# A change to a kernel

A Trainium2 kernel in Tile. Each change is traced through the code before it is run; then its result is given, and at the end why.

## The inputs

From the reference program:

~~~python
D_MODEL = 1024
BATCH = 1
SEQ = 2048
DEPTH = 1
CTX_LEN = 256
GRID_W = 64
ROPE_THETA = 10000.0
Q_BLOCK = 128
LN_EPS = 1e-5
RMS_EPS = 1e-6
SUBLN_EPS = 1e-5
MLA_HEADS = 8
MLA_NOPE = 64
MLA_ROPE = 32
MLA_V = 64
MLA_Q_LORA = 384
MLA_KV_LORA = 256
MLA_WIDTH = MLA_HEADS * MLA_V
MLA_SCALE = (MLA_NOPE + MLA_ROPE) ** -0.5
DIFF_HEADS = 4
DIFF_HD = 64
DIFF_WIDTH = DIFF_HEADS * 2 * DIFF_HD
DIFF_SCALE = DIFF_HD ** -0.5
IN_SPLITS = (
    MLA_Q_LORA,
    MLA_KV_LORA,
    MLA_ROPE,
    MLA_WIDTH,
    DIFF_WIDTH,
    DIFF_WIDTH,
    DIFF_WIDTH,
    DIFF_WIDTH,
    2 * D_MODEL,
)
N_IN = sum(IN_SPLITS)
IN_OFFSETS = tuple(int(o) for o in np.cumsum(IN_SPLITS)[:-1])
ALPHA = (2 * DEPTH) ** 0.25
BETA = (8 * DEPTH) ** -0.25
kernel_name = "hybrid_mla_diffattn_dit_layer"
_drawn_inputs = setup_inputs
def setup_inputs(seed: int = 0) -> dict:
    key = jax.random.key(seed)
    ks = jax.random.split(key, 20)
    nrm = lambda k, shape, s: jax.random.normal(k, shape, jnp.float32) * s
    L, D = DEPTH, D_MODEL
    return {
        "x": nrm(ks[0], (BATCH, SEQ, D), 1.0),
        "c": nrm(ks[1], (BATCH, D), 1.0),
        "ctx": nrm(ks[2], (BATCH, CTX_LEN, D), 1.0),
        "c_ctx": nrm(ks[3], (D,), 1.0),
        "w_mod": nrm(ks[4], (L, D, 3 * D), 0.5 * D ** -0.5),
        "b_mod": nrm(ks[5], (L, 3 * D), 0.01),
        "w_in": nrm(ks[6], (L, D, N_IN), D ** -0.5),
        "mla_q_norm": 1.0 + nrm(ks[7], (L, MLA_Q_LORA), 0.01),
        "mla_kv_norm": 1.0 + nrm(ks[8], (L, MLA_KV_LORA), 0.01),
        "w_uq": nrm(ks[9], (L, MLA_Q_LORA, MLA_HEADS * (MLA_NOPE + MLA_ROPE)), MLA_Q_LORA ** -0.5),
        "w_ukv": nrm(ks[10], (L, MLA_KV_LORA, MLA_HEADS * (MLA_NOPE + MLA_V)), MLA_KV_LORA ** -0.5),
        "diff_lambda": nrm(ks[11], (L, 4, DIFF_HD), 0.1),
        "diff_subln": 1.0 + nrm(ks[12], (L, 2 * DIFF_HD), 0.01),
        "w_oa": nrm(ks[13], (L, MLA_WIDTH, D), BETA * MLA_WIDTH ** -0.5),
        "w_ob": nrm(ks[14], (L, DIFF_WIDTH, D), BETA * DIFF_WIDTH ** -0.5),
        "w_out": nrm(ks[15], (L, D, D), BETA * D ** -0.5),
        "ln_g": 1.0 + nrm(ks[16], (L, D), 0.01),
        "ln_b": nrm(ks[17], (L, D), 0.01),
    }
def setup_inputs(seed=0):
    import zlib
    import numpy as np
    out = dict(_drawn_inputs(seed))
    spreads = {}
    factors = {'ctx': 8.0,
     'c_ctx': 8.0,
     'b_mod': 8.0,
     'mla_q_norm': 8.0,
     'mla_kv_norm': 8.0,
     'w_uq': 8.0,
     'w_ukv': 6.794,
     'diff_lambda': 8.0,
     'diff_subln': 64.0,
     'w_oa': 6.748,
     'ln_g': 31.871,
     'ln_b': 32.84,
     'w_ob': 3.148}
    for name, (base, spread) in spreads.items():
        noise = np.random.default_rng([zlib.crc32(name.encode()), seed]).standard_normal(out[name].shape)
        drawn = base * np.exp(spread * noise) if base else spread * noise
        out[name] = __import__('jax').numpy.asarray(drawn.astype(out[name].dtype))
    for name, factor in factors.items():
        out[name] = (out[name] * factor).astype(out[name].dtype)
    return out
~~~

## The kernel

This version passes the check below. Parts that the changes do not touch are left out, as marked.

~~~python
import math
from contextlib import ExitStack
import concourse.bass as bass
import concourse.tile as tile
from concourse import mybir
from concourse.masks import make_identity
from concourse._compat import with_exitstack
F32 = mybir.dt.float32
F32R = mybir.dt.float32r
F16 = mybir.dt.float16
I32 = mybir.dt.int32
AF = mybir.ActivationFunctionType
ALU = mybir.AluOpType
PSUM = bass.MemoryType.PSUM
DRAM = bass.MemoryType.DRAM
P = 128
D = 1024
NL = 2048
NC = 256
NT = NL + NC
KT = D // P
NKT = NT // P
H = 8
G = 4
LN_EPS = 1e-5
RMS_EPS = 1e-6
SUB_EPS = 1e-5
MLA_SCALE = 96.0 ** -0.5
DIFF_SCALE = 64.0 ** -0.5
LAM_INIT = 0.8 - 0.6 * math.exp(0.0)
ALPHA = 2.0 ** 0.25
PSC = 16384.0
# ... lines 33 to 39 stand in the diff
MASK16 = [i ^ 16 for i in range(32)]
@with_exitstack
def layer_kernel(ctx: ExitStack, tc: tile.TileContext, x, c, ctxt, c_ctx, w_mod, b_mod, w_in,
                 mla_q_norm, mla_kv_norm, w_uq, w_ukv, diff_lambda, diff_subln, w_oa, w_ob, w_out,
                 ln_g, ln_b, rope_m, rope_d, out):
    nc = tc.nc
    pe, dve, act, pool, sp = nc.tensor, nc.vector, nc.scalar, nc.gpsimd, nc.sync
    LQ = act
    x, ctxt = x[0], ctxt[0]
    w_mod, b_mod, w_in, w_uq, w_ukv = w_mod[0], b_mod[0], w_in[0], w_uq[0], w_ukv[0]
    w_oa, w_ob, w_out = w_oa[0], w_ob[0], w_out[0]
    out = out[0]
    cp = ctx.enter_context(tc.tile_pool(name="consts", bufs=1))
    dr = ctx.enter_context(tc.tile_pool(name="scratch", bufs=1, space=DRAM))
    def dram(name, shape, dt):
        return dr.tile(shape, dt, tag=name, name=name)
    hT_s = [dram(f"hT{b}", [P, 2, KT, 512], F32) for b in range(2)]
    cq_s = [dram(f"cq{t}", [P, NL], F32) for t in range(3)]
    ckv_s = [dram(f"ckv{t}", [P, NT], F32) for t in range(2)]
    qn_s = [dram(f"qn{t}", [P, 2, NL], F32) for t in range(4)]
    qr_s = [dram(f"qr{t}", [P, 2, NL], F32) for t in range(2)]
    kn_s = [dram(f"kn{t}", [P, 2, NT], F32) for t in range(4)]
    kr_s = dram("kr", [32, 2, NT], F32)
    v_s = [dram(f"v{t}", [P, NT], F32) for t in range(4)]
# ... lines 64 to 73 stand in the diff
    ones = cp.tile([P, P], F32, tag="ones", name="ones")
    pool.memset(ones, 1.0)
    def split(t32, hi, lo, eng_hi=act, eng_lo=dve):
        if eng_hi is act:
            act.copy(hi, t32)
        else:
            eng_hi.tensor_copy(hi, t32)
        eng_lo.tensor_tensor(lo, t32, hi.bitcast(F32) if hi.dtype == F32R else hi, op=ALU.subtract)
    def mm3(ps, w, m, first, last):
        (wh, wl), (mh, ml) = w, m
        pe.matmul(ps, wh, mh, start=first, stop=False)
# ... lines 85 to 94 stand in the diff
        dve.tensor_tensor(q, q, r, op=ALU.mult)
        return q
    def row_rsqrt(tp, ps_pool, tag, sqs, cnt, eps, n):
        m = n // P
        pss = ps_pool.tile([P, 512], F32, tag=tag, name="pss")
        for t in range(m):
            for k, s2 in enumerate(sqs):
                pe.matmul(pss[:, t:t + 1], s2[:, t * P:(t + 1) * P], ones[:, 0:1], start=(k == 0), stop=(k == len(sqs) - 1))
        ms = tp.tile([P, 4], F32, tag="ms", name="ms", bufs=1)
        dve.tensor_scalar(ms[:, :m], pss[:, :m], 1.0 / cnt, eps, op0=ALU.mult, op1=ALU.add)
        pr = ps_pool.tile([P, 512], F32, tag=tag, name="prow")
        for t0 in range(0, m, 2):
            r = rsqrt(tp, ms[:, t0:t0 + 2], 2)
            for t in range(2):
                pe.transpose(pr[:, (t0 + t) * P:(t0 + t + 1) * P], r[:, t:t + 1].broadcast_to((P, P)), ident)
        return pr[:, :n]
    def rdma(o, i):
        sp.dma_start(o.bitcast(F32) if o.dtype == F32R else o, i.bitcast(F32) if i.dtype == F32R else i)
    cols = cp.tile([P, 22], F32, tag="cols", name="cols")
    s1 = cp.tile([P, KT, 2], F32, tag="s1", name="s1")
    shf = cp.tile([P, KT, 2], F32, tag="shf", name="shf")
    sc = cp.tile([P, KT, 2], F32, tag="sc", name="sc")
    lamc = cp.tile([P, 4], F32, tag="lamc", name="lamc")
    subc = cp.tile([P, 1], F32, tag="subc", name="subc")
    vmax = cp.tile([P, 2, 36], F32, tag="vmax", name="vmax")
    pool.memset(vmax, 0.0)
    vsc = cp.tile([P, 4], F32, tag="vsc", name="vsc")
# ... lines 122 to 129 stand in the diff
        hf_p = st.enter_context(tc.tile_pool(name="pxf", bufs=2, side="right"))
        mst = ExitStack()
        sp0 = mst.enter_context(tc.tile_pool(name="pm0", bufs=1))
        mp = mst.enter_context(tc.tile_pool(name="pm1", bufs=8))
        cc = sp0.tile([P, 2, KT], F32, tag="cc", name="cc")
        sp.dma_start(cc[:, 0, :], c[0].rearrange("(p j) -> p j", j=KT))
        sp.dma_start(cc[:, 1, :], c_ctx.rearrange("(p j) -> p j", j=KT))
        th = sp0.tile([P, 2, KT], F32, tag="th", name="th")
        act.activation(th, cc, AF.Tanh, scale=0.5)
        dve.scalar_tensor_tensor(th, th, 1.0, cc, op0=ALU.add, op1=ALU.mult)
        dve.tensor_scalar(sc.rearrange("p j i -> p i j"), th, 0.5, None, op0=ALU.mult)
        rows = sp0.tile([22, P], F32, tag="rows", name="rows")
        act.dma_start(rows[0:16, :], b_mod[0:2048].rearrange("(r p) -> r p", p=P))
        act.dma_start(rows[16:19, :], mla_q_norm[0].rearrange("(r p) -> r p", p=P))
        act.dma_start(rows[19:21, :], mla_kv_norm[0].rearrange("(r p) -> r p", p=P))
        act.dma_start(rows[21:22, :], diff_subln)
        pr = ps_t.tile([P, 512], F32, tag="pt", name="pr")
        pe.transpose(pr[:, :22], rows, ident[:22, :22])
        act.copy(cols, pr[:, :22])
        dve.tensor_scalar(subc, cols[:, 21:22], 1.0 - LAM_INIT, None, op0=ALU.mult)
        lb = sp0.tile([P, 4, 64], F32, tag="lb", name="lb")
        act.dma_start(lb, diff_lambda[0].rearrange("a b -> (a b)").partition_broadcast(P))
# ... lines 152 to 154 left out
        dve.tensor_reduce(lsum, lpr, axis=mybir.AxisListType.X, op=ALU.add)
        lex = sp0.tile([P, 4], F32, tag="lex", name="lex")
        act.activation(lex[:, 0:2], lsum, AF.Exp)
        dve.tensor_tensor(lamc[:, 0:1], lex[:, 1:2], lex[:, 0:1], op=ALU.subtract)
        dve.tensor_scalar(lamc[:, 0:1], lamc[:, 0:1], -LAM_INIT, None, op0=ALU.add)
        dve.scalar_tensor_tensor(lamc[:, 1:2], lamc[:, 0:1], -1.0, lamc[:, 0:1], op0=ALU.mult, op1=ALU.max)
        dve.tensor_scalar(lamc[:, 1:2], lamc[:, 1:2], float(NT), 1.0, op0=ALU.mult, op1=ALU.add)
        dve.tensor_scalar(lamc[:, 2:3], lamc[:, 1:2].bitcast(I32), -math.log(2.0) * 2.0 ** -23,
                          math.log(2.0) * (127 + 15) - 0.15, op0=ALU.mult, op1=ALU.add)
        wm = w_mod.rearrange("(p j) n -> p j n", j=KT)
        mrow = sp0.tile([2, 2048], F32, tag="mrow", name="mrow")
        pm = ps_t.tile([P, 512], F32, tag="pt", name="pm")
        for q in range(8):
            cs = slice(q * 256, (q + 1) * 256)
            wmt = mp.tile([P, KT, 256], F32, tag="wmt", name="wmt")
            sp.dma_start(wmt, wm[:, :, cs])
            pq = ps_p.tile([2, 512], F32, tag="pp", name="pq")
            for j in range(KT):
                pe.matmul(pq[:, :256], sc[:, j, :], wmt[:, j, :], start=(j == 0), stop=(j == KT - 1))
            act.copy(mrow[:, cs], pq[:, :256])
            for t in range(2 * q, 2 * q + 2):
                pe.transpose(pm[:, 2 * t:2 * t + 2], mrow[:, t * P:(t + 1) * P], ident[:2, :2])
        pmv = pm[:, :32].rearrange("p (t i) -> p t i", i=2)
        dve.tensor_tensor(shf, pmv[:, 0:8, :], cols[:, 0:8].unsqueeze(2).broadcast_to((P, 8, 2)), op=ALU.add)
# ... lines 179 to 190 stand in the diff
            i = 0 if lat else 1
            n = 512 if lat else 256
            src = x[(bi - 1) * 512:bi * 512, :] if lat else ctxt
            xt = []
            for r in range(n // P):
                t = xp.tile([P, D], F32, tag="xt", name="xt")
                sp.dma_start(t, src[r * P:(r + 1) * P, :])
                xt.append(t)
            hb = []
            for jj in range(4):
                slot = 0 if not lat else 1 + (bi - 1) % 2
                h = hp.tile([P, 2, 2, n], F32R, tag=f"hT{slot}_{jj}", name=f"hT{bi}_{jj}")
                for a in range(2):
                    j = 2 * jj + a
                    pt = ps_t.tile([P, 512], F32, tag="pt", name="pt")
                    for r in range(n // P):
                        pe.transpose(pt[:, r * P:(r + 1) * P], xt[r][:, j * P:(j + 1) * P], ident)
                    hf = hf_p.tile([P, 512], F32, tag="hf", name="hf")
                    act.activation(h[:, 0, a, :], pt[:, :n], AF.Identity, bias=shf[:, j, i:i + 1], scale=s1[:, j, i:i + 1])
                    dve.tensor_scalar(hf[:, :n], pt[:, :n], s1[:, j, i:i + 1], shf[:, j, i:i + 1],
                                      op0=ALU.mult, op1=ALU.add)
                    (dve if a else pool).tensor_tensor(h[:, 1, a, :], hf[:, :n], h[:, 0, a, :].bitcast(F32), op=ALU.subtract)
                if bi >= 3:
                    rdma(hT_s[bi - 3][:, :, 2 * jj:2 * jj + 2, :], h)
                hb.append(h)
            hts[bi] = hb
        def weights(c0, m):
            raw = rp.tile([P, KT, P], F32, tag="raw", name="raw")
            sp.dma_start(raw[:, :, :m], wi[:, :, c0:c0 + m])
            w = [wp.tile([P, KT, P], F32R, tag=f"w{i}", name=f"w{i}") for i in range(2)]
            split(raw[:, :, :m], w[0][:, :, :m], w[1][:, :, :m], eng_lo=pool)
            return w
        def project(w, bi, m=P):
            n = 512 if bi > 0 else 256
            pp = ps_p.tile([P, 512], F32, tag="pp", name="pp")
            for j in range(KT):
                h = hts[bi][j // 2]
                mm3(pp[:m, :n], (w[0][:, j, :m], w[1][:, j, :m]), (h[:, 0, j % 2, :], h[:, 1, j % 2, :]),
                    j == 0, j == KT - 1)
# ... lines 230 to 246 left out
        def tiles_c():
            def done(dst, k_side):
                def f(bi, pp, n, k0, i0):
                    o = csp.tile([P, 512], F32, tag="o", name="o")
                    act.copy(o[:, :n], pp[:, :n])
                    c0 = k0 if k_side else i0
# ... lines 253 to 256 left out
        def tiles_qk(blocks):
            b0 = max(blocks[0], 1)
            td = sq.tile([P, 2, 1024], F32, tag="td", name="td", bufs=1)
            sp.dma_start(td, rope_d[:, :, (b0 - 1) * 512:(b0 + 1) * 512])
            def done(t):
                m = P if t >= 0 else 32
                def f(bi, pp, n, k0, i0):
                    s = sq.tile([P, 2, 512], F32R, tag="st", name="st")
                    src = pp
                    if bi > 0:
                        if t >= 0:
                            tb = td[:, :, (bi - b0) * 512:(bi - b0 + 1) * 512]
                        else:
                            tb = sq.tile([32, 2, 512], F32, tag="st", name="tbk")
                            sp.dma_start(tb, rope_m[0:32, :, i0:i0 + 512])
                        src = roped(tp, pp, m, 512, MASK16 if t >= 0 else MASK8, tb)
                    split(src[:m, :n], s[:m, 0, :n], s[:m, 1, :n])
                    if t < 0:
                        rdma(kr_s[:, :, k0:k0 + n], s[:m, :, :n])
                        return
                    for a in range(2):
                        sa = s[a * 64:(a + 1) * 64, :, :n]
                        if t < 4:
                            rdma(dk_s[t][:, :, a, k0:k0 + n].rearrange("l d n -> d l n"), sa)
                        else:
                            rdma(dq_s[t - 4][:, a, :, i0:i0 + n], sa)
                return f
            return ([(O_KR, 32, done(-1))] + [(O_DK + t * P, P, done(t)) for t in range(4)] +
                    [(O_DQ + t * P, P, done(4 + t)) for t in range(4)])
# ... lines 286 to 288 left out
        def tiles_v():
            def done(t):
                def f(bi, pp, n, k0, i0):
                    abs_max(1, t * 5 + bi, pp[:, :n])
                    o = csp.tile([P, 512], F32, tag="o", name="ov")
                    act.copy(o[:, :n], pp[:, :n])
                    sp.dma_start(dv_s[t][:, k0:k0 + n], o[:, :n])
                return f
            return [(O_DV + t * P, P, done(t)) for t in range(4)]
        def tiles_gates():
            def done(t):
                def f(bi, pp, n, k0, i0):
                    o = csp.tile([P, 512], F32, tag="o", name="o")
# ... lines 302 to 308 stand in the diff
        wkv = [bw.tile([P, 2, 1024], F32R, tag=f"wkv{i}", name=f"wkv{i}") for i in range(2)]
        def up_weights():
            for k in range(2):
                raw = rp.tile([P, D], F32, tag="raw", name="rawk")
                src = w_ukv[k * P:(k + 1) * P, :].rearrange("p (h d) -> p h d", h=H)
                sp.dma_start(raw[:, :512].rearrange("p (h d) -> p h d", h=H), src[:, :, 0:64])
                sp.dma_start(raw[:, 512:].rearrange("p (h d) -> p h d", h=H), src[:, :, 64:128])
                split(raw, wkv[0][:, k, :], wkv[1][:, k, :], eng_lo=pool)
            for k in range(3):
                raw = rp.tile([P, D], F32, tag="raw", name="rawq")
                src = w_uq[k * P:(k + 1) * P, :].rearrange("p (h d) -> p h d", h=H)
                sp.dma_start(raw[:, :512].rearrange("p (h d) -> p h d", h=H), src[:, :, 0:64])
                sp.dma_start(raw[:, 512:768].rearrange("p (h d) -> p h d", h=H), src[:, :, 64:96])
                split(raw[:, :768], wuq[0][:, k, :], wuq[1][:, k, :], eng_lo=pool)
        def normed(ui):
            lat = ui > 0
            k0, i0 = ui * 256, (ui - 1) * 256
            cn = []
            for lo_k, hi_k, src, c0 in ((3, 5, ckv_s, k0), (0, 3, cq_s, i0)):
# ... lines 328 to 330 left out
                cf = [bt.tile([P, 256], F32, tag="t", name="cf") for _ in range(nk)]
                s2 = []
                for k in range(nk):
                    sp.dma_start(cf[k], src[k][:, c0:c0 + 256])
                    s2.append(bt.tile([P, 256], F32, tag="t", name="s2"))
                    act.activation(s2[k], cf[k], AF.Square)
                r = row_rsqrt(bt, ps_t, "pt", s2, P * nk, RMS_EPS, 256)
                ck = []
                for k in range(nk):
                    if k % 2 == 0:
                        cp2 = xp.tile([P, 2, 2, 256], F32R, tag="xt", name="cn")
                    ck.append(cp2[:, :, k % 2, :])
                    dve.scalar_tensor_tensor(cf[k], cf[k], cols[:, 16 + lo_k + k:17 + lo_k + k], r,
                                             op0=ALU.mult, op1=ALU.mult)
                    split(cf[k], ck[k][:, 0, :], ck[k][:, 1, :], eng_lo=pool)
                cn.append(ck)
            return cn
        def up(ui, cn):
            lat = ui > 0
            k0, i0 = ui * 256, (ui - 1) * 256
            def two(wt, nk, ck, c0):
                pb = ps_b.tile([P, 2, 256], F32, tag="pb", name="pb")
                for a in range(2):
                    for k in range(nk):
                        cs = slice(c0 + a * P, c0 + (a + 1) * P)
# ... lines 356 to 360 left out
                s = sq.tile([P, 2, 2, 256], F32R, tag="st", name="kst")
# ... lines 362 to 378 left out
                s = sq.tile([P, 2, 2, 256], F32R, tag="st", name="qst")
# ... lines 380 to 388 left out
        def value_scale(kind):
# ... lines 390 to 392 left out
            pe.transpose(pvm[:, :P], vm[:, 0:1], ident)
# ... lines 394 to 398 left out
            pe.matmul(pvb[:, 0:2], ones[0:1, :], vrow[:, 0:2], start=True, stop=True)
            act.copy(vsc[:, 2 + kind:3 + kind], pvb[:, 0:1])
            dve.reciprocal(vsc[:, kind:kind + 1], vsc[:, 2 + kind:3 + kind])
        def residual_gate():
            for hf in range(2):
                ga = tp.tile([P, 512], F32, tag="t", name="ga")
                for q in range(4):
                    wmt = rp.tile([P, KT, P], F32, tag="raw", name="wmg")
                    sp.dma_start(wmt, wm[:, :, 2048 + (4 * hf + q) * P:2048 + (4 * hf + q + 1) * P])
                    gq = ga[:, q * P:(q + 1) * P]
                    for j in range(KT):
                        if j == 0:
                            dve.tensor_scalar(gq, wmt[:, j, :], sc[:, j, 0:1], None, op0=ALU.mult)
                        else:
                            dve.scalar_tensor_tensor(gq, wmt[:, j, :], sc[:, j, 0:1], gq, op0=ALU.mult, op1=ALU.add)
                pg = ps_t.tile([1, 512], F32, tag="pt", name="pg")
                pe.matmul(pg, ones[:, 0:1], ga, start=True, stop=True)
                grow = bt.tile([1, 512], F32, tag="tb", name="grow", bufs=2)
                sp.dma_start(grow, b_mod[2048 + hf * 512:2560 + hf * 512].rearrange("(o n) -> o n", o=1))
                dve.tensor_tensor(grow, pg, grow, op=ALU.add)
                dve.tensor_scalar(grow, grow, 0.25, None, op0=ALU.mult)
                sp.dma_start(gr_s[:, hf * 512:(hf + 1) * 512], grow)
        def run(tiles, blocks, ups=()):
            ups = list(ups)
            cn = normed(ups[0]) if ups else None
            for _ in paired(tiles, blocks):
                if ups:
                    nx = normed(ups[1]) if len(ups) > 1 else None
                    up(ups.pop(0), cn)
                    cn = nx
        for bi in range(3):
            build_h(bi)
        run(tiles_c(), (0, 1, 2))
        up_weights()
        run(tiles_qk((0, 1, 2)), (0, 1, 2), range(5))
        run(tiles_v(), (0, 1, 2))
        residual_gate()
        run(tiles_gates(), (1, 2))
# ... lines 437 to 459 stand in the diff
        def ldma(o, i):
            LQ.dma_start(o.bitcast(F32) if o.dtype == F32R else o, i.bitcast(F32) if i.dtype == F32R else i)
        def gate_units():
            for b in range(2, 4):
                hs = []
                for jj in range(4):
# ... lines 466 to 472 stand in the diff
                        raw = fr.tile([P, 4, P], F32, tag="raw", name="fraw")
                        LQ.dma_start(raw, wi[:, j0:j0 + 4, c0:c0 + P])
                        w = [fw.tile([P, 4, P], F32R, tag=f"w{i}", name=f"fw{i}") for i in range(2)]
                        split(raw, w[0], w[1], eng_lo=pool)
                        for j in range(j0, j0 + 4):
                            mm3(pp, (w[0][:, j - j0, :], w[1][:, j - j0, :]),
                                (hs[j // 2][:, 0, j % 2, :], hs[j // 2][:, 1, j % 2, :]), j == 0, j == KT - 1)
                    o = fo.tile([P, 512], F32, tag="fo", name="fo")
# ... lines 481 to 487 stand in the diff
        mark = [None]
        def after(ins):
            return tc.issue_after(ins) if ins is not None else ExitStack()
        def fill(n):
            acc[0] += n
            while acc[0] >= 1.0:
                with after(mark[0]), tc.high_priority(offset=-2000):
                    next(filler, None)
                acc[0] -= 1.0
        last = [None]
        def softmax_tile(qk, ks, scale, shift):
            s = spool.tile([P, NT], F32, tag="s", name="s")
            z = sm.tile([P, 4], F32, tag="z", name="z")
            for g in range(3):
                ps = ps_s.tile([P, 1024], F32, tag="ps", name="ps")
                for i, (qa, sel) in enumerate(qk):
                    ka = sel(ks[g])
                    for c0, n in ((0, 512), (512, 256)):
                        pe.matmul(ps[:, c0:c0 + n], qa, ka[:, c0:c0 + n], start=(i == 0), stop=(i == len(qk) - 1))
# ... lines 507 to 510 left out
            if isinstance(shift, float):
                dve.tensor_scalar(z[:, 0:1], z[:, 2:3], z[:, 2:3], 2.0 ** 40, op0=ALU.mult, op1=ALU.is_lt)
                last[0] = dve.scalar_tensor_tensor(z[:, 1:2], z[:, 0:1], shift, z[:, 2:3], op0=ALU.mult, op1=ALU.add).ins
                b = z[:, 1:2]
            elif shift is not None:
                dve.scalar_tensor_tensor(z[:, 0:1], z[:, 2:3], -1.0, z[:, 2:3], op0=ALU.mult, op1=ALU.min)
                dve.scalar_tensor_tensor(z[:, 0:1], z[:, 0:1], 2.0 ** -22, shift, op0=ALU.mult, op1=ALU.add)
                last[0] = dve.tensor_tensor(z[:, 1:2], z[:, 0:1], z[:, 2:3], op=ALU.add).ins
# ... lines 519 to 521 left out
        def new_pts():
            return [ptp.tile([P, 2, 9, 2, P], F16, tag="pt", name="pt") for _ in range(2)]
        def transposed(pts, i, s):
            for e in range(2):
# ... lines 526 to 528 left out
                pool.tensor_tensor(hl[:, 1], se, hl[:, 0], op=ALU.subtract)
                sp.dma_start_transpose(pts[e][:, :, :, i, :].rearrange("p l k q -> p (l k) q"),
                                       hl.rearrange("p l n -> p (l n)"))
        def av(pts, passes, dst, zis, parts):
            pz = ps_s.tile([P, 256], F32, tag="ps", name="pz")
            for i in range(2):
                pe.transpose(pz[:, i * P:(i + 1) * P], zis[i].broadcast_to((P, P)), ident)
            o = op_.tile([P, 256], F32, tag="o", name="o")
            act.copy(o, pz)
            po = ps_o.tile([P, 256], F32, tag="po", name="po")
            for kt in range(NKT):
                hi, lo = [pts[kt // 9][:, l, kt % 9].rearrange("p i q -> p (i q)") for l in range(2)]
                lst = passes(kt, hi, lo)
                for i, (w, m) in enumerate(lst):
                    pe.matmul(po, w, m, start=(kt == 0 and i == 0), stop=(kt == NKT - 1 and i == len(lst) - 1))
                if (kt + 1) * parts % NKT < parts and kt < NKT - 1:
                    yield
            dve.tensor_tensor(o, po, o, op=ALU.mult)
            LQ.dma_start(dst, o)
# ... lines 548 to 588 left out
        def load_k(kind, h):
            ks = []
            for g in range(3):
                k = kp.tile([P, 2, 768], F32R, tag="k", name="k")
                cs = slice(g * 768, (g + 1) * 768)
# ... lines 594 to 600 left out
        def load_v(kind, h):
            sv = vsc[:, kind:kind + 1]
            hl = [p16.tile([P, 2, 1152], F16, tag="hl", name="vhl") for _ in range(1 + kind)]
            for i in range(4):
                raw = vr.tile([P, 576], F32, tag="vr", name="vraw")
                cs = slice(i * 576, (i + 1) * 576)
# ... lines 607 to 612 left out
                else:
                    ldma(raw, dv_s[h][:, cs])
                    hi, lo = [hl[i // 2][:, l, (i % 2) * 576:(i % 2 + 1) * 576] for l in range(2)]
                    act.activation(hi, raw, AF.Identity, scale=sv)
                    dve.scalar_tensor_tensor(lo, raw, sv, hi, op0=ALU.mult, op1=ALU.subtract)
            vv = []
            for t in hl:
                vt = vp.tile([P, 2, 9, P], F16, tag="v", name="vt")
                sp.dma_start_transpose(vt.rearrange("p l k d -> p (l k) d"), t.rearrange("p l n -> p (l n)"))
                vv.append(vt)
            return vv if kind else vv[0].rearrange("p l k d -> p (l k) d")
        units = [(1, g, u) for g in range(G) for u in range(NL // 256)]
        units += [(0, h, u) for h in range(H) for u in range(NL // 256)]
# ... lines 626 to 630 left out
        for n_ in range(len(units) + LAG):
            soft = None
            if n_ < len(units):
# ... lines 634 to 638 left out
                pts, zis = new_pts(), []
                soft = (mla_soft if kind == 0 else diff_soft)(qt, ks, pts, zis)
                if n_ + 1 < len(units):
                    qn = load_q(*units[n_ + 1])
            parts = (2 if kind == 0 else 4)
            g = None
            if len(pend) == LAG or (soft is None and pend):
                g = pend.pop(0)(parts)
            for _ in range(parts):
                if soft is not None:
                    next(soft, None)
                if g is not None:
                    next(g, None)
                fill(FILL[kind] / parts)
            if soft is not None:
                def job(parts, kind=kind, h=h, u=u, vv=vv, pts=pts, zis=zis):
                    c0 = u * 256
                    if kind == 0:
                        def f(kt, hi, lo):
                            return [(vv[:, kt, :], hi), (vv[:, kt, :], lo)]
                        return av(pts, f, oa_s[h][:, :, c0:c0 + 256].rearrange("l d q -> (l d) q"), zis, parts)
# ... lines 660 to 773 stand in the diff
def _rope_tables():
    import numpy as np
    t = np.arange(NL)
    pos = [(t // 64).astype(np.float32), (t % 64).astype(np.float32)]
    def table(dim):
        half = dim // 2
        nf = half // 2
        inv = (np.float32(10000.0) ** (-np.arange(nf, dtype=np.float32) / np.float32(nf))).astype(np.float32)
        res = np.zeros((P, 2, NL), np.float32)
# ... lines 783 to 789 left out
def kernel(**inputs):
# ... lines 791 to 798 left out
    for name, a in given:
        a = _np.ascontiguousarray(a)
        arrays[f"in_{name}_dram"] = a
        args.append(nc.dram_tensor(f"in_{name}_dram", a.shape, _mybir.dt.from_np(a.dtype), kind="ExternalInput").ap())
    for i, (shape, dtype) in enumerate(_OUTS):
        dt = _mybir.dt.from_np(_np.dtype(dtype))
        args.append(nc.dram_tensor(f"out_{i}_dram", shape, dt, kind="ExternalOutput").ap())
# ... lines 806 to 809 left out
~~~

## The check

Each version is built for the chip and then run in the instruction-level simulator with its race detector on. The run must end, and the outputs must be finite and agree with the reference within bounds. A version can fail by a data race, a semaphore race, a deadlock, NaN or inf, wrong values, a read of memory that it has not written, or a refusal by the build. The simulator fills memory that was never written with NaN and refuses most reads of bytes that still belong to an earlier tile. Tile gives a tile its slot at its first write; tiles of one tag take their slots in the order in which the code first writes them, while other ready work may be reordered; a deadlock over slots is found when the kernel is built. The race detector takes semaphore waits and drains, with what follows from them, as order. Queue order serves between TensorE's matmuls and transposes, except in the row-tile case below; on another engine it does not order a compute instruction's write after an earlier compute instruction's read, whatever the distance. It also counts as data races, when nothing orders them, two engines on one PSUM bank and 32-partition quadrant, reads included; two matmuls from different row tiles of one tiling mode into one bank and quadrant; and two Pool instructions in which different Q7 cores both read or both write the same 16 partitions, the cores being counted from each operand's start partition. A wait on an engine's compute instruction covers its earlier compute instructions. Most reads of SBUF or PSUM bytes last written under another tensor's name are refused, padding included.

## Change 1, to the kernel above

~~~diff
--- before.py
+++ after.py
@@ -33,7 +33,8 @@
 LN_PSC = math.log(PSC)
 VSC = 16384.0
 ONE_T = False
-FILL = (0.2, 1.1)
+FILL = (0.22, 1.0)
+NG = 23
 O_CQ, O_CKV, O_KR, O_GA, O_DQ, O_DK, O_DV, O_GD, O_MG = (
     0, 384, 640, 672, 1184, 1696, 2208, 2720, 3232)
 MASK8 = [i ^ 8 for i in range(32)]
@@ -64,10 +65,10 @@
     dq_s = [dram(f"dq{g}", [64, 2, 2, NL], F32) for g in range(G)]
     dk_s = [dram(f"dk{g}", [2, 64, 2, NT], F32) for g in range(G)]
     dv_s = [dram(f"dv{g}", [P, NT], F32) for g in range(G)]
-    oa_s = [dram(f"oa{h}", [2, 64, NL], F32) for h in range(H)]
-    od_s = [dram(f"od{g}", [P, NL], F32) for g in range(G)]
-    gt_s = [dram(f"gt{t}", [P, NL], F32) for t in range(24)]
-    y_s = [dram(f"y{b}", [P, 2, KT, 512], F32) for b in range(4)]
+    oa_s = dram("oa", [H, 2, 64, NL], F32)
+    od_s = dram("od", [P, G, NL], F32)
+    gt_s = dram("gt", [P, 24, NL], F32)
+    y_s = dram("y", [P, NL // P, 2, KT, P], F32)
     gr_s = dram("gr", [1, D], F32)
     ident = cp.tile([P, P], F32, tag="ident", name="ident")
     make_identity(nc, ident)
@@ -85,10 +86,10 @@
         pe.matmul(ps, wh, ml, start=False, stop=False)
         pe.matmul(ps, wl, mh, start=False, stop=last)
     def rsqrt(tp, ms, n):
-        r = tp.tile([P, 2], F32, tag="rs", name="rs_r", bufs=3)[:, :n]
+        r = tp.tile([P, 8], F32, tag="rs", name="rs_r", bufs=3)[:, :n]
         act.activation(r, ms, AF.Sqrt)
         dve.reciprocal(r, r)
-        q = tp.tile([P, 2], F32, tag="rs", name="rs_q", bufs=3)[:, :n]
+        q = tp.tile([P, 8], F32, tag="rs", name="rs_q", bufs=3)[:, :n]
         dve.tensor_tensor(q, r, r, op=ALU.mult)
         dve.tensor_tensor(q, q, ms, op=ALU.mult)
         dve.tensor_scalar(q, q, -0.5, 1.5, op0=ALU.mult, op1=ALU.add)
@@ -122,8 +123,8 @@
     wi = w_in.rearrange("(j p) n -> p j n", p=P)
     with ExitStack() as st:
         ps_t = st.enter_context(tc.tile_pool(name="ppt", bufs=2, space=PSUM))
+        ps_b = st.enter_context(tc.tile_pool(name="ppb", bufs=2, space=PSUM))
         ps_p = st.enter_context(tc.tile_pool(name="ppp", bufs=4, space=PSUM))
-        ps_b = st.enter_context(tc.tile_pool(name="ppb", bufs=2, space=PSUM))
         rp = st.enter_context(tc.tile_pool(name="pwr", bufs=2, side="right"))
         wp = st.enter_context(tc.tile_pool(name="pww", bufs=2, side="right"))
         xp = st.enter_context(tc.tile_pool(name="px", bufs=5, side="right"))
@@ -179,12 +180,12 @@
         dve.tensor_tensor(s1, pmv[:, 8:16, :], cols[:, 8:16].unsqueeze(2).broadcast_to((P, 8, 2)), op=ALU.add)
         dve.tensor_scalar(s1, s1, 1.0, None, op0=ALU.add)
         mst.close()
-        hp = st.enter_context(tc.tile_pool(name="ph", bufs=1))
-        csp = st.enter_context(tc.tile_pool(name="pcs", bufs=2))
-        tp = st.enter_context(tc.tile_pool(name="pt_", bufs=4))
-        sq = st.enter_context(tc.tile_pool(name="pst", bufs=2))
         bw = st.enter_context(tc.tile_pool(name="bw", bufs=1))
         bt = st.enter_context(tc.tile_pool(name="bt", bufs=8))
+        sq = st.enter_context(tc.tile_pool(name="pst", bufs=2))
+        hp = st.enter_context(tc.tile_pool(name="ph", bufs=1))
+        tp = st.enter_context(tc.tile_pool(name="pt_", bufs=4))
+        csp = st.enter_context(tc.tile_pool(name="pcs", bufs=2))
         hts = {}
         def build_h(bi):
             lat = bi > 0
@@ -302,7 +303,7 @@
                     act.activation(o, pp, AF.Tanh, scale=0.5)
                     if t < 8:
                         dve.scalar_tensor_tensor(o, o, 1.0, pp, op0=ALU.add, op1=ALU.mult)
-                    sp.dma_start(gt_s[t][:, i0:i0 + 512], o)
+                    sp.dma_start(gt_s[:, t, i0:i0 + 512], o)
                 return f
             return [(O_GA + t * P if t < 4 else O_GD + (t - 4) * P, P, done(t)) for t in range(24)]
         wuq = [bw.tile([P, 3, 768], F32R, tag=f"wuq{i}", name=f"wuq{i}") for i in range(2)]
@@ -437,23 +438,25 @@
         for bi in (3, 4):
             build_h(bi)
         run(tiles_c(), (3, 4))
-        run(tiles_v() + tiles_qk((3, 4)), (3, 4), range(5, 9))
+        qk = tiles_qk((3, 4))
+        run(tiles_v() + qk[:4], (3, 4), range(5, 9))
         value_scale(0)
         value_scale(1)
+        run(qk[4:] + tiles_gates()[NG:], (3, 4))
     with ExitStack() as st:
         kp = st.enter_context(tc.tile_pool(name="ck", bufs=4))
+        qp_ = st.enter_context(tc.tile_pool(name="cq", bufs=2))
+        vr = st.enter_context(tc.tile_pool(name="cvr", bufs=2))
         vp = st.enter_context(tc.tile_pool(name="cv", bufs=3))
-        vr = st.enter_context(tc.tile_pool(name="cvr", bufs=2))
-        qp_ = st.enter_context(tc.tile_pool(name="cq", bufs=2))
+        sm = st.enter_context(tc.tile_pool(name="csm", bufs=12))
+        op_ = st.enter_context(tc.tile_pool(name="co", bufs=2))
         spool = st.enter_context(tc.tile_pool(name="cs", bufs=5))
         p16 = st.enter_context(tc.tile_pool(name="c16", bufs=4))
         ptp = st.enter_context(tc.tile_pool(name="cpt", bufs=4))
-        sm = st.enter_context(tc.tile_pool(name="csm", bufs=12))
-        op_ = st.enter_context(tc.tile_pool(name="co", bufs=2))
-        fh = st.enter_context(tc.tile_pool(name="fh", bufs=4))
-        fr = st.enter_context(tc.tile_pool(name="fr", bufs=3))
-        fw = st.enter_context(tc.tile_pool(name="fw", bufs=3))
-        fo = st.enter_context(tc.tile_pool(name="fo", bufs=1))
+        fh = st.enter_context(tc.tile_pool(name="fh", bufs=4, side="right"))
+        fr = st.enter_context(tc.tile_pool(name="fr", bufs=3, side="right"))
+        fw = st.enter_context(tc.tile_pool(name="fw", bufs=3, side="right"))
+        fo = st.enter_context(tc.tile_pool(name="fo", bufs=1, side="right"))
         ps_s = st.enter_context(tc.tile_pool(name="cps", bufs=3, space=PSUM))
         ps_o = st.enter_context(tc.tile_pool(name="cpo", bufs=1, space=PSUM))
         ps_f = st.enter_context(tc.tile_pool(name="cpf", bufs=1, space=PSUM))
@@ -466,7 +469,7 @@
                     h = fh.tile([P, 2, 2, 512], F32R, tag="h", name="fhT")
                     ldma(h, hT_s[b - 2][:, :, 2 * jj:2 * jj + 2, :])
                     hs.append(h)
-                for t in range(24):
+                for t in range(NG):
                     c0 = O_GA + t * P if t < 4 else O_GD + (t - 4) * P
                     pp = ps_f.tile([P, 512], F32, tag="pf", name="pf")
                     for j0 in range(0, KT, 4):
@@ -481,7 +484,7 @@
                     act.activation(o, pp, AF.Tanh, scale=0.5)
                     if t < 8:
                         dve.scalar_tensor_tensor(o, o, 1.0, pp, op0=ALU.add, op1=ALU.mult)
-                    LQ.dma_start(gt_s[t][:, b * 512:(b + 1) * 512], o)
+                    LQ.dma_start(gt_s[:, t, b * 512:(b + 1) * 512], o)
                     yield
         filler = gate_units()
         acc = [0.0]
@@ -660,114 +663,131 @@
                     def f(kt, hi, lo):
                         wh, wl = [vv[kt // 9][:, l, kt % 9, :] for l in range(2)]
                         return [(wh, hi), (wh, lo), (wl, hi)]
-                    return av(pts, f, od_s[h][:, c0:c0 + 256], zis, parts)
+                    return av(pts, f, od_s[:, h, c0:c0 + 256], zis, parts)
                 pend.append(job)
         for _ in filler:
             pass
     with ExitStack() as st:
-        wp = st.enter_context(tc.tile_pool(name="e1w", bufs=1))
-        rp = st.enter_context(tc.tile_pool(name="e1r", bufs=2))
-        up_ = st.enter_context(tc.tile_pool(name="e1u", bufs=16))
-        ip = st.enter_context(tc.tile_pool(name="e1i", bufs=2))
-        tp = st.enter_context(tc.tile_pool(name="e1t", bufs=8))
-        gp = st.enter_context(tc.tile_pool(name="e1m", bufs=3))
-        yp = st.enter_context(tc.tile_pool(name="e1y", bufs=3))
-        ps_y = st.enter_context(tc.tile_pool(name="e1p", bufs=3, space=PSUM))
-        ps_r = st.enter_context(tc.tile_pool(name="e1pr", bufs=2, space=PSUM))
-        wo = [wp.tile([P, KT, D], F32R, tag=f"wo{i}", name=f"wo{i}") for i in range(2)]
-        for k in range(KT):
-            raw = rp.tile([P, D], F32, tag="raw", name="rawo")
-            sp.dma_start(raw, (w_oa if k < 4 else w_ob)[(k % 4) * P:(k % 4 + 1) * P, :])
-            split(raw, wo[0][:, k, :], wo[1][:, k, :])
-        def gated(b):
-            cs = slice(b * 512, (b + 1) * 512)
-            us = []
+        wp = st.enter_context(tc.tile_pool(name="ew", bufs=1, side="right"))
+        rp = st.enter_context(tc.tile_pool(name="er", bufs=2, side="right"))
+        def load_split(tags, rows, gate):
+            w = []
             for k in range(KT):
-                gt = ip.tile([P, 512], F32, tag="g", name="g")
-                rdma(gt, gt_s[k][:, cs])
-                uf = tp.tile([P, 512], F32, tag="t", name="uf")
-                if k < 4:
-                    ab = ip.tile([P, 2, 512], F32, tag="ab", name="ab")
-                    for e in range(2):
-                        rdma(ab[e * 64:(e + 1) * 64], oa_s[2 * k + e][:, :, cs].rearrange("l d q -> d l q"))
-                    pool.tensor_tensor(uf, ab[:, 0, :], ab[:, 1, :], op=ALU.add)
-                    dve.tensor_tensor(uf, uf, gt, op=ALU.mult)
-                else:
-                    od = ip.tile([P, 512], F32, tag="od", name="od")
-                    rdma(od, od_s[k - 4][:, cs])
-                    s2 = tp.tile([P, 512], F32, tag="t", name="s2")
-                    act.activation(s2, od, AF.Square)
-                    r = row_rsqrt(tp, ps_r, "pr", [s2], P, SUB_EPS, 512)
-                    pool.tensor_tensor(uf, od, gt, op=ALU.mult)
-                    dve.scalar_tensor_tensor(uf, uf, subc, r, op0=ALU.mult, op1=ALU.mult)
-                u = up_.tile([P, 2, 512], F32R, tag="u", name="u")
-                split(uf, u[:, 0, :], u[:, 1, :])
-                us.append(u)
-            return us
-        nxt = gated(0)
-        for b in range(4):
-            cs = slice(b * 512, (b + 1) * 512)
-            us, nxt = nxt, (gated(b + 1) if b < 3 else None)
-            for t in range(KT):
-                mg = gp.tile([P, 2, 512], F32, tag="mg", name="mg")
-                for i in range(2):
-                    rdma(mg[:, i, :], gt_s[8 + 8 * i + t][:, cs])
-                py = ps_y.tile([P, 2, 512], F32, tag="py", name="py")
-                for i in range(2):
-                    for k in range(4):
-                        kk = 4 * i + k
-                        mm3(py[:, i, :], [w[:, kk, t * P:(t + 1) * P] for w in wo],
-                            (us[kk][:, 0, :], us[kk][:, 1, :]), k == 0, k == 3)
-                dve.scalar_tensor_tensor(mg, mg, 1.0, py, op0=ALU.add, op1=ALU.mult)
-                yf = tp.tile([P, 512], F32, tag="t", name="yf")
-                pool.tensor_tensor(yf, mg[:, 0, :], mg[:, 1, :], op=ALU.add)
-                y = yp.tile([P, 2, 512], F32R, tag="y", name="y")
-                split(yf, y[:, 0, :], y[:, 1, :])
-                rdma(y_s[b][:, :, t, :], y)
-    with ExitStack() as st:
-        wp = st.enter_context(tc.tile_pool(name="e2w", bufs=1))
-        rp = st.enter_context(tc.tile_pool(name="e2r", bufs=2))
+                raw = rp.tile([P, D], F32, tag="raw", name="rawe")
+                sp.dma_start(raw, rows(k))
+                if gate is not None:
+                    pool.tensor_tensor(raw, raw, gate, op=ALU.mult)
+                w.append([wp.tile([P, D], F32R, tag=f"{tags}{i}_{k}", name=f"{tags}{i}_{k}") for i in range(2)])
+                split(raw, w[k][0], w[k][1])
+            return w
+        with ExitStack() as s1_:
+            tp = s1_.enter_context(tc.tile_pool(name="e1t", bufs=4))
+            ip = s1_.enter_context(tc.tile_pool(name="e1i", bufs=2))
+            up_ = s1_.enter_context(tc.tile_pool(name="e1u", bufs=12))
+            gp = s1_.enter_context(tc.tile_pool(name="e1m", bufs=3))
+            yp = s1_.enter_context(tc.tile_pool(name="e1y", bufs=3))
+            ps_r = s1_.enter_context(tc.tile_pool(name="e1pr", bufs=1, space=PSUM))
+            ps_y = s1_.enter_context(tc.tile_pool(name="e1p", bufs=4, space=PSUM))
+            def gated(b):
+                cs = slice(b * 256, (b + 1) * 256)
+                od = ip.tile([P, G, 256], F32, tag="od", name="od")
+                rdma(od, od_s[:, :, cs])
+                gt = ip.tile([P, KT, 256], F32, tag="g", name="g", bufs=1)
+                rdma(gt, gt_s[:, 0:KT, cs])
+                s2 = ip.tile([P, G, 256], F32, tag="s2", name="s2", bufs=1)
+                act.activation(s2, od, AF.Square)
+                pss = ps_r.tile([P, 512], F32, tag="pss", name="pss")
+                for i in range(8):
+                    pe.matmul(pss[:, i:i + 1], s2[:, i // 2, (i % 2) * P:(i % 2 + 1) * P], ones[:, 0:1], start=True, stop=True)
+                ms = tp.tile([P, 8], F32, tag="ms", name="ms", bufs=1)
+                dve.tensor_scalar(ms, pss[:, :8], 1.0 / P, SUB_EPS, op0=ALU.mult, op1=ALU.add)
+                r = rsqrt(tp, ms, 8)
+                pr = ps_r.tile([P, G, 256], F32, tag="pr", name="prow")
+                for i in range(8):
+                    pe.transpose(pr[:, i // 2, (i % 2) * P:(i % 2 + 1) * P], r[:, i:i + 1].broadcast_to((P, P)), ident)
+                us = []
+                for k in range(KT):
+                    uf = tp.tile([P, 256], F32, tag="t", name="uf")
+                    if k < 4:
+                        ab = ip.tile([P, 2, 256], F32, tag="ab", name="ab")
+                        for e in range(2):
+                            rdma(ab[e * 64:(e + 1) * 64], oa_s[2 * k + e][:, :, cs].rearrange("l d q -> d l q"))
+                        pool.tensor_tensor(uf, ab[:, 0, :], ab[:, 1, :], op=ALU.add)
+                        dve.tensor_tensor(uf, uf, gt[:, k, :], op=ALU.mult)
+                    else:
+                        pool.tensor_tensor(uf, od[:, k - 4, :], gt[:, k, :], op=ALU.mult)
+                        dve.scalar_tensor_tensor(uf, uf, subc, pr[:, k - 4, :], op0=ALU.mult, op1=ALU.mult)
+                    u = up_.tile([P, 2, 256], F32R, tag="u", name="u")
+                    split(uf, u[:, 0, :], u[:, 1, :])
+                    us.append(u)
+                return us
+            wo = load_split("wo", lambda k: (w_oa if k < 4 else w_ob)[(k % 4) * P:(k % 4 + 1) * P, :], None)
+            nxt = gated(0)
+            for b in range(8):
+                cs = slice(b * 256, (b + 1) * 256)
+                us, nxt = nxt, (gated(b + 1) if b < 7 else None)
+                for t in range(KT):
+                    mg = gp.tile([P, 2, 256], F32, tag="mg", name="mg")
+                    rdma(mg, gt_s[:, 8 + t:24:8, cs])
+                    py = ps_y.tile([P, 2, 256], F32, tag="py", name="py")
+                    for i in range(2):
+                        for k in range(4):
+                            kk = 4 * i + k
+                            mm3(py[:, i, :], [w[:, t * P:(t + 1) * P] for w in wo[kk]],
+                                (us[kk][:, 0, :], us[kk][:, 1, :]), k == 0, k == 3)
+                    dve.scalar_tensor_tensor(mg, mg, 1.0, py, op0=ALU.add, op1=ALU.mult)
+                    yf = tp.tile([P, 256], F32, tag="yf", name="yf", bufs=2)
+                    pool.tensor_tensor(yf, mg[:, 0, :], mg[:, 1, :], op=ALU.add)
+                    y = yp.tile([P, 2, 256], F32R, tag="y", name="y")
+                    split(yf, y[:, 0, :], y[:, 1, :])
+                    for l in range(2):
+                        rdma(y_s[:, 2 * b:2 * b + 2, l, t, :], y[:, l, :].rearrange("p (s q) -> p s q", q=P))
+                if b == 0:
+                    gb = rp.tile([P, D], F32, tag="gb", name="gb", bufs=1)
+                    rdma(gb, gr_s[0].partition_broadcast(P))
+                    wz = load_split("wz", lambda k: w_out[k * P:(k + 1) * P, :], gb)
         yp = st.enter_context(tc.tile_pool(name="e2y", bufs=3))
         xp = st.enter_context(tc.tile_pool(name="e2x", bufs=3))
+        cb = st.enter_context(tc.tile_pool(name="e2c", bufs=1))
+        sm = st.enter_context(tc.tile_pool(name="e2s", bufs=4))
         zp = st.enter_context(tc.tile_pool(name="e2z", bufs=3))
-        sm = st.enter_context(tc.tile_pool(name="e2s", bufs=4))
         ps_z = st.enter_context(tc.tile_pool(name="e2p", bufs=4, space=PSUM))
-        bc = wp.tile([P, 3, D], F32, tag="bc", name="bc")
-        rdma(bc[:, 0, :], gr_s[0].partition_broadcast(P))
-        sp.dma_start(bc[:, 1, :], ln_g[0].partition_broadcast(P))
-        sp.dma_start(bc[:, 2, :], ln_b[0].partition_broadcast(P))
-        wo = [wp.tile([P, KT, D], F32R, tag=f"wz{i}", name=f"wz{i}") for i in range(2)]
-        for k in range(KT):
-            raw = rp.tile([P, D], F32, tag="raw", name="rawz")
-            sp.dma_start(raw, w_out[k * P:(k + 1) * P, :])
-            split(raw, wo[0][:, k, :], wo[1][:, k, :])
-        for t in range(NL // P):
+        bc = cb.tile([P, 2, D], F32, tag="bc", name="bc")
+        sp.dma_start(bc[:, 0, :], ln_g[0].partition_broadcast(P))
+        sp.dma_start(bc[:, 1, :], ln_b[0].partition_broadcast(P))
+        NTT = NL // P
+        for t in range(NTT):
             y = yp.tile([P, 2, KT, P], F32R, tag="y", name="yt")
-            rdma(y[:, 0], y_s[t // 4][:, 0, :, (t % 4) * P:(t % 4 + 1) * P])
-            rdma(y[:, 1], y_s[t // 4][:, 1, :, (t % 4) * P:(t % 4 + 1) * P])
+            rdma(y, y_s[:, t])
             xt = xp.tile([P, D], F32, tag="x", name="xt")
             sp.dma_start(xt, x[t * P:(t + 1) * P, :])
             pz = ps_z.tile([P, 2, 512], F32, tag="pz", name="pz")
-            for k in range(KT):
-                for i, (yy, ww) in enumerate(((0, 0), (0, 1), (1, 0))):
-                    for n in range(2):
-                        pe.matmul(pz[:, n, :], y[:, yy, k, :], wo[ww][:, k, n * 512:(n + 1) * 512],
-                                  start=(k == 0 and i == 0), stop=(k == KT - 1 and i == 2))
             z = zp.tile([P, D], F32, tag="z", name="z")
-            dve.tensor_tensor(z, pz.rearrange("p a n -> p (a n)"), bc[:, 0, :], op=ALU.mult)
-            dve.scalar_tensor_tensor(z, xt, ALPHA, z, op0=ALU.mult, op1=ALU.add)
             bs = sm.tile([P, 2, 6], F32, tag="bs", name="bs")
-            for i in range(2):
-                dve.bn_stats(bs[:, i, :], z[:, i * 512:(i + 1) * 512])
+            halves = ((0, 1),) if t < NTT - 1 else ((0,), (1,))
+            for ns in halves:
+                for k in range(KT):
+                    for i, (yy, ww) in enumerate(((0, 0), (0, 1), (1, 0))):
+                        for n in ns:
+                            pe.matmul(pz[:, n, :], y[:, yy, k, :], wz[k][ww][:, n * 512:(n + 1) * 512],
+                                      start=(k == 0 and i == 0), stop=(k == KT - 1 and i == 2))
+                c0, c1 = ns[0] * 512, (ns[-1] + 1) * 512
+                dve.scalar_tensor_tensor(z[:, c0:c1], xt[:, c0:c1], ALPHA, pz.rearrange("p a n -> p (a n)")[:, c0:c1],
+                                         op0=ALU.mult, op1=ALU.add)
+                for n in ns:
+                    dve.bn_stats(bs[:, n, :], z[:, n * 512:(n + 1) * 512])
             mv = sm.tile([P, 2], F32, tag="mv", name="mv")
             dve.bn_aggr(mv, bs)
             ve = sm.tile([P, 1], F32, tag="ve", name="ve")
             dve.tensor_scalar(ve, mv[:, 1:2], LN_EPS, None, op0=ALU.add)
             r = rsqrt(sm, ve, 1)
-            dve.tensor_scalar(z, z, mv[:, 0:1], r, op0=ALU.subtract, op1=ALU.mult)
-            pool.tensor_tensor(z, z, bc[:, 1, :], op=ALU.mult)
-            pool.tensor_tensor(z, z, bc[:, 2, :], op=ALU.add)
-            sp.dma_start(out[t * P:(t + 1) * P, :], z)
+            for n in range(2):
+                zn = z[:, n * 512:(n + 1) * 512]
+                dve.tensor_scalar(zn, zn, mv[:, 0:1], r, op0=ALU.subtract, op1=ALU.mult)
+                eng = dve if t == NTT - 1 and n == 1 else pool
+                eng.tensor_tensor(zn, zn, bc[:, 0, n * 512:(n + 1) * 512], op=ALU.mult)
+                eng.tensor_tensor(zn, zn, bc[:, 1, n * 512:(n + 1) * 512], op=ALU.add)
+                sp.dma_start(out[t * P:(t + 1) * P, n * 512:(n + 1) * 512], zn)
 _INS = ['x', 'c', 'ctx', 'c_ctx', 'w_mod', 'b_mod', 'w_in', 'mla_q_norm', 'mla_kv_norm', 'w_uq', 'w_ukv',
         'diff_lambda', 'diff_subln', 'w_oa', 'w_ob', 'w_out', 'ln_g', 'ln_b']
 _OUTS = [((1, NL, D), 'float32')]
~~~

### Trace

1. The diff, hunk by hunk.
 - Constants: `FILL` becomes (0.22, 1.0) and `NG = 23` is new.
 - DRAM scratch: `oa_s`, `od_s`, `gt_s`, `y_s` become single tiles.
 - `rsqrt`: tag "rs" widens from [P,2] to [P,8].
 - Phase-A pools: `ps_b` opens before `ps_p`, and the left SBUF pools are reordered.
 - Gates: stores become `gt_s[:, t, ...]`.
 - Runs: the last phase-A run is cut in two, with `value_scale` between and gate tile 23 added.
 - Attention pools: reordered, and fh/fr/fw/fo go to the right side.
 - Filler: `range(NG)` and the new `gt_s` index.
 - Epilogue: blocks of 256, `up_` with 12 slots, batched statistics, `wz` loaded early with the gate folded in, output handled in halves.

2. Gate coverage. `run(tiles_gates(), (1, 2))` writes t=0..23 for columns 0..1023. The filler writes t=0..22 at `b * 512` for b=2,3, that is 1024..2047. Is t=23 missing there? `tiles_gates()[NG:]` is the single t=23, run on blocks (3,4), whose `i0` is 1024 and 1536. All 24 × 2048 columns are written under the name `gt`. `hts[3]` and `hts[4]` are still live for it.

3. Filler count: 2 × 23 = 46 yields. The diff units add 32 × 1.0 and the MLA units 64 × 0.22 = 14.08, giving 46.08; `for _ in filler` drains any remainder. No unit is lost to rounding.

4. Split run. `tiles_qk` gives KR, DK0..3, DQ0..3. `qk[:4]` with four V tiles is 8 tiles for 4 ups; `qk[4:]` with gate 23 is 6. Do all ups run? `paired` is left out. The (0,1,2) run must serve 5 ups from 9 tiles, which fits one yield per pair, and 8 tiles then give 4 yields for `range(5, 9)`. Both `value_scale` calls thus follow the V tiles and the last up. `td` covers columns 1024..2047 and stays live through both runs; no other `td` is made afterwards.

5. Phase-A and attention space. PSUM stays 2+2+4 banks. The sums of the SBUF pools are unchanged by reordering or by side; "rs" is three slots of 32 bytes. `mst` closes before `bw` opens, so the left stack is in order.

6. Epilogue SBUF, in bytes per partition. Right: `wo` and `wz` are 32 × 4096 = 131072; raw 2 × 4096 and gb 4096 make 12288; together 143360. Left: t 4096, yf 2048, od 8192, g 8192, s2 4096, ab 4096, u 12 × 2048 = 24576, mg 6144, y 6144; together 67584. Sum 210944. Small tiles ms 32 and rs 96 add 128. Consts: ident and ones 1024, cols 88, s1/shf/sc 192, lamc 16, subc 4, vmax 288, vsc 16, or 1628; rounded to 32 bytes per tile, 1696. Total 212768 against about 208 KiB, leaving little. The Trainium skill's SBUF page gives about 208 KiB usable after the descriptor scratch. This fits narrowly; rounding to 128 bytes would not fit, so a risk stays here. After `s1_` closes, the left side needs 24576+12288+8192+12288 plus small tiles, which is less.

7. Epilogue PSUM. `pss` takes one bank, `pr` [P,4,256] two, `py` 4 × one: 7. Then `pz` 4 × 2 = 8, after `s1_` has closed. Both halves of `py` share a bank: does i=1's start damage i=0? The Trainium skill's PSUM page says first_mm clears bits, not data, and the i=0 group has ended at k=3, so its sums stay. The eight columns of `pss` are single start/stop matmuls, safe likewise. `pr` transposes write 512-byte pieces, none crossing a bank.

8. Slots of `u`: 12 for 8 per block, with `gated(b + 1)` written before block b's matmuls. gated(0) takes 0..7, gated(1) k=0..3 takes 8..11, and k=4 must wait for block 0's tiles, released after t=7. Does block 0 need anything held up behind that wait? gated(1)'s `uf` for k=4..7 fill the four "t" slots and stay. Block 0 uses `mg`, `py`, `y` and `yf`, the last under its own tag "yf", none of them held. Its matmuls need only u 0..7 and `wo`. They are ready work and proceed; block 0 ends and k=4..7 get slots.

9. Middle trip b=3 and the end. gated(4) gets four `u` slots, and its `uf` k=4..7 park again. `pr`, `g` and `s2` (one slot each) are last read by gated(b)'s `uf` lines, which all run before the park, so gated(b+1) can reuse them. At b=7 there is no gated call. The `wz` loads at b=0 use "raw" and own tags, outside this chain. No cycle forms.

10. Statistics. s2[:, i // 2, (i % 2) * P ...] against a ones column puts group i//2, half i%2, in column i. `rsqrt(tp, ms, 8)` fits [P,8], and the transposes put the same i back at `pr[:, i // 2, ...]`. `pr[:, k - 4, :]` reads group k-4. `od_s[:, h, c0:c0+256]` holds d on partitions, so the layout agrees.

11. Indices. `gt_s[:, 8 + t:24:8, cs]` gives 8,16 at t=0, 12,20 at t=4, 15,23 at t=7: two rows each, as `mg` needs. `y_s[:, 2*b:2*b+2, l, t, :]` is [P,2,128], equal to the rearranged source; for b=7 it reaches tiles 14,15. `y_s[:, t]` reads [P,2,KT,P], all written. `oa_s[2 * k + e]` matches the writer `oa_s[h]`.

12. Gate folding. `gb` is `gr_s[0]` broadcast; multiplying column n of `w_out` by it before the split equals scaling the product afterwards, including the 0.25. `bc` shrinks to ln_g at 0 and ln_b at 1, as used.

13. Operand rules. Pool gets only SBUF operands (`raw`, `gb`, `od`, `gt`, `ab`, `mg`, `uf`, `yf`, `z`, `bc`). Each DVE instruction has at most one PSUM tensor: `pss`, `py`, `pr`, or `pz` with `xt`. On the last row tile, DVE reads the n=0 bank of `pz` while PE writes the n=1 bank: different banks. `bn_stats` covers both halves before `bn_aggr`. Each half of `z` is scaled and shifted by one engine, then stored; these are tracked tile dependencies.

14. Weighing. No certain fault was found. The riskiest places are the narrow margin in step 6 and the 12-slot `u` rotation, which `yf = tp.tile([P, 256], F32, tag="yf", name="yf", bufs=2)` keeps free of a cycle. The forecast is a pass, with a build refusal for space as the main alternative.

Verdict before the run: it passes the check (chance of passing: 83 in 100).

### Result

The version passed the check.

## Why change 1 passed

A near version deadlocked:

~~~text
DeadlockException: Deadlock detected!
Tile mg_24232 (needed by I-24233, InstDMACopy from kernel.py::113) is waiting for a slot of tag 'mg' (without tag= or offset=, a tile's tag is its name) of pool 'e1m' (bufs=3); all of that tag's slots are held by mg_24127, mg_24162, mg_24197.
Tile ab_24518 (needed by I-24519, InstDMACopy from kernel.py::113) is waiting for a slot of tag 'ab' (without tag= or offset=, a tile's tag is its name) of pool 'e1i' (bufs=2); all of that tag's slots are held by ab_24500, ab_24509.
[cut]
~~~

From that version to this one:

~~~diff
--- before.py
+++ after.py
@@ -737,5 +737,5 @@
                                 (us[kk][:, 0, :], us[kk][:, 1, :]), k == 0, k == 3)
                     dve.scalar_tensor_tensor(mg, mg, 1.0, py, op0=ALU.add, op1=ALU.mult)
-                    yf = tp.tile([P, 256], F32, tag="t", name="yf")
+                    yf = tp.tile([P, 256], F32, tag="yf", name="yf", bufs=2)
                     pool.tensor_tensor(yf, mg[:, 0, :], mg[:, 1, :], op=ALU.add)
                     y = yp.tile([P, 2, 256], F32R, tag="y", name="y")
~~~

The place most easily broken is the `u` rotation. `up_` has 12 slots, and `gated(b + 1)` is written before block b's matmuls. Eight slots hold block b, so gated(b+1) gets four for k=0..3. Its `uf` for k=4..7 then fill the four "t" slots of `e1t` and wait for `u` tiles that only block b's `mm3` calls release.

In the near version `yf = tp.tile([P, 256], F32, tag="t", name="yf")` asks for a fifth "t" slot. Without `yf`, `mg` is never read out, so it stays held. The message shows this: `mg_24232` waits while `mg_24127`, `mg_24162` and `mg_24197` fill all three slots. Block b stops, so `u` is never freed and the cycle closes. `ab_24518` waiting on two held `ab` tiles is likely the next gated call, whose `uf` stand behind `yf` in tag order. The cut message names neither "t" nor `u`; those links come from the code.

`tag="yf", name="yf", bufs=2` takes `yf` out of that tag, so block b drains and frees `u`. The deciding rule is that tiles of one tag share its slots in code order, which the check states; the counts come from the code.

On a chip. No chip run of this version is shown, and a pass in the simulator leaves that open.

The trace in hindsight. The forecast was right. Step 8 decided it: it found four `uf` parked in "t" and ruled the cycle out by `yf`'s own tag, exactly what the near version lacks; step 9 carried it through later blocks.

One statement in step 9 is false, without effect on the verdict. It says that `s2` is last read by the `uf` lines, but no `uf` line reads `s2`: its last readers are the `pe.matmul(pss[:, i:i + 1], s2[...` calls. Those also run before the park, so `s2` is free for the next call all the same. The conclusions of the other steps hold.

The sums in step 6 recount to 67584 + 143360 = 210944, and 212768 with small tiles and constants, narrowly under about 208 KiB. The run settles that the space fits, and so, by step 6, that tiles are not rounded to 128 bytes. Step 4 rested on the left-out body of `paired`; the pass shows that this run order of ups and `value_scale` works. The `i0` values that step 2 uses for `tiles_gates` also come from left-out code.

To carry over. When a change writes the next block's preparation ahead of the current block with fewer output slots than two blocks need, count which temporaries park waiting for those slots, and check that the current block's own temporaries use a different tag from the parked ones, or that the shared tag has a slot left for them.
